# A change to a kernel

A Trainium2 kernel in raw Bass for eight cores. Each change is traced through the code before it is run; then its result is given, and at the end why.

## The inputs

From the reference program:

~~~python
D_MODEL = 1024
BATCH = 8
SEQ = 4096
DEPTH = 4
CHUNK = 64
MEM_TOKENS = 256
N_EVEN = (DEPTH + 1) // 2
N_ODD = DEPTH // 2
HGRN_HEADS = 4
HGRN_DK = 128
HGRN_DV = 128
HGRN_KEY = HGRN_HEADS * HGRN_DK
HGRN_VAL = HGRN_HEADS * HGRN_DV
SSD_HEADS = 8
SSD_HEADDIM = 64
SSD_DINNER = SSD_HEADS * SSD_HEADDIM
SSD_GROUPS = 2
SSD_STATE = 128
SSD_CONV = 4
SSD_CONV_CH = SSD_DINNER + 2 * SSD_GROUPS * SSD_STATE
AB_SPLIT_SIZES = (HGRN_KEY, HGRN_KEY, HGRN_VAL, HGRN_VAL, SSD_DINNER, SSD_CONV_CH, SSD_HEADS)
AB_IN = sum(AB_SPLIT_SIZES)
AB_OUT = HGRN_VAL + SSD_DINNER
CONF_KERNEL = 31
XATTN_HEADS = 4
XATTN_HD = D_MODEL // XATTN_HEADS
D_FF = 4 * D_MODEL
EPS = 1e-6
kernel_name = "hybrid_hgrn2_ssd_conformer_trunk"
def setup_inputs(seed: int = 0) -> dict:
    key = jax.random.key(seed)
    ks = iter(jax.random.split(key, 64))
    f32 = jnp.float32
    def nrm(shape, scale):
        return jax.random.normal(next(ks), shape, f32) * scale
    def gain(shape):
        return 1.0 + 0.02 * jax.random.normal(next(ks), shape, f32)
    D = D_MODEL
    dt0 = jnp.exp(jax.random.uniform(next(ks), (N_EVEN, SSD_HEADS), f32) * (jnp.log(0.1) - jnp.log(0.001)) + jnp.log(0.001))
    return {
        "x": nrm((BATCH, SEQ, D), 1.0),
        "mem": nrm((BATCH, MEM_TOKENS, D), 1.0),
        "mem_norm_w": gain((D,)),
        "norm_mix_w": gain((DEPTH, D)),
        "ab_w_in": nrm((N_EVEN, D, AB_IN), D ** -0.5),
        "hgrn_lb_logits": nrm((N_EVEN, HGRN_KEY), 0.5),
        "hgrn_out_norm_w": gain((N_EVEN, HGRN_VAL)),
        "ssd_conv_w": nrm((N_EVEN, SSD_CONV, SSD_CONV_CH), SSD_CONV ** -0.5),
        "ssd_conv_b": nrm((N_EVEN, SSD_CONV_CH), 0.02),
        "ssd_dt_bias": dt0 + jnp.log(-jnp.expm1(-dt0)),
        "ssd_a_log": jnp.log(jax.random.uniform(next(ks), (N_EVEN, SSD_HEADS), f32, 1.0, 16.0)),
        "ssd_d": gain((N_EVEN, SSD_HEADS)),
        "ssd_norm_w": gain((N_EVEN, SSD_DINNER)),
        "ab_w_out": nrm((N_EVEN, AB_OUT, D), AB_OUT ** -0.5),
        "cv_w_pw1": nrm((N_ODD, D, 2 * D), D ** -0.5),
        "cv_b_pw1": nrm((N_ODD, 2 * D), 0.02),
        "cv_w_dw": nrm((N_ODD, CONF_KERNEL, D), CONF_KERNEL ** -0.5),
        "cv_b_dw": nrm((N_ODD, D), 0.02),
        "cv_ln_w": gain((N_ODD, D)),
        "cv_ln_b": nrm((N_ODD, D), 0.02),
        "cv_w_pw2": nrm((N_ODD, D, D), D ** -0.5),
        "cv_b_pw2": nrm((N_ODD, D), 0.02),
        "norm_xattn_w": gain((DEPTH, D)),
        "xattn_wq": nrm((DEPTH, D, D), D ** -0.5),
        "xattn_wk": nrm((DEPTH, D, D), D ** -0.5),
        "xattn_wv": nrm((DEPTH, D, D), D ** -0.5),
        "xattn_wo": nrm((DEPTH, D, D), D ** -0.5),
        "norm_mlp_w": gain((DEPTH, D)),
        "mlp_w1": nrm((DEPTH, D, D_FF), D ** -0.5),
        "mlp_w2": nrm((DEPTH, D_FF, D), D_FF ** -0.5),
        "final_norm_w": gain((D,)),
    }
~~~

## The kernel

This version passes the check below. Parts that the changes do not touch are left out, as marked.

~~~python
import numpy as np
import concourse.bass as bass
import concourse.mybir as mybir
from concourse.bass_utils import run_bass_kernel_spmd
F32 = mybir.dt.float32
BF16 = mybir.dt.bfloat16
ALU = mybir.AluOpType
AF = mybir.ActivationFunctionType
ENGS = ("pe", "act", "dve", "pool", "sp")
D = 1024
T = 4096
TB = 512
NST = T // TB
KC = 8
MEM = 256
DFF = 4096
EPS = 1e-6
AB_IN = 3592
class Op:
    __slots__ = ("eng", "idx", "fn", "deps", "dma_waits", "signal", "val", "dma_sem")
    def __init__(self, eng, idx, fn):
        self.eng = eng
        self.idx = idx
        self.fn = fn
        self.deps = {}
        self.dma_waits = {}
        self.signal = False
        self.val = 0
        self.dma_sem = None
class Prog:
    def __init__(self, nc):
        self.nc = nc
        self.ops = {e: [] for e in ENGS}
        self.seen = {e: {} for e in ENGS}
        self.seen_dma = {e: {} for e in ENGS}
        self.lastw = {}
        self.readers = {}
        self.dma_sems = {}
        self.dma_last = {}
        self.esem = {}
        self.inherit = {}
        self.bufkeys = {}
        self.read_hook = None
        self.pending = []
        self.out_tokens = []
        self.do_schedule = True
        self.gseq = 0
        self.gseq_c = {}
        self.gseq_d = {}
        self.opclk = {}
        self.dmaclk = {}
        self.dma_prev = {}
    @staticmethod
    def _bufname(k):
        return k[0] if isinstance(k, tuple) else k
    def _record(self, op, tok, reads, writes):
        eng = op.eng
        cc = {}
        cd = {}
        def add(t):
            if t is None:
                return
            if t[0] == "c":
                _, se, si = t
                if se == eng and se == "pe":
                    return
                if cc.get(se, -1) < si:
                    cc[se] = si
            else:
                _, sn, val = t
                if cd.get(sn, 0) < val:
                    cd[sn] = val
# ... lines 73 to 89 left out
        for _, kind, a, b in cands:
# ... lines 91 to 125 left out
    DEF_W = {"pe": 256, "act": 384, "dve": 384, "pool": 512, "sp": 0}
    def op(self, eng, fn, reads=(), writes=(), w=None):
        self.pending.append(("c", eng, None, fn, tuple(reads), tuple(writes), w, False))
        if self.read_hook is not None:
            self.read_hook(reads)
    def dma(self, eng, semname, fn, reads=(), writes=(), w=None, is_out=False):
        self.pending.append(("d", eng, semname, fn, tuple(reads), tuple(writes), w, is_out))
    class _Fake:
        def __init__(self):
            self.call = None
        def __getattr__(self, name):
            def f(*a, **k):
                self.call = (name, a, k)
                return self
            return f
    @staticmethod
    def _fsize(ap):
        n = 1
        for d in ap.shape[1:]:
            n *= d
        return n
    ACT_CLS = None
    def _probe(self, fn, want_cls=False):
        fk = Prog._Fake()
        try:
# ... lines 151 to 179 left out
        kind, eng, _, fn, _, _, w, _ = rec
# ... lines 181 to 197 left out
        self.pending = []
# ... lines 199 to 213 left out
    def _schedule(self, recs):
# ... lines 215 to 219 left out
        for i, r in enumerate(recs):
# ... lines 221 to 230 left out
            for k in r[4]:
                readers.setdefault(k, []).append(i)
            for k in r[5]:
                lastw[k] = i
                readers[k] = []
            preds[i].discard(i)
        lastsem = {}
        for i, r in enumerate(recs):
            if r[0] == "d":
                j = lastsem.get(r[2])
                if j is not None:
                    preds[i].add(j)
                lastsem[r[2]] = i
        succs = [[] for _ in range(n)]
        indeg = [0] * n
        for i in range(n):
            indeg[i] = len(preds[i])
            for j in preds[i]:
                succs[j].append(i)
        durs = [self._dur(r) for r in recs]
        acls = [self._probe(r[3], want_cls=True) if r[1] == "act" and r[0] == "c" else None for r in recs]
        cur_cls = [None]
        blevel = [0.0] * n
# ... lines 254 to 267 left out
        LAT = 0.35
# ... lines 269 to 311 left out
        return order
    def _op_now(self, eng, fn, reads=(), writes=()):
        o = Op(eng, len(self.ops[eng]), fn)
        self.ops[eng].append(o)
        tok = ("c", eng, o.idx)
        self._record(o, tok, reads, writes)
        return tok
    def _dma_now(self, eng, semname, fn, reads=(), writes=()):
        if semname not in self.dma_sems:
            self.dma_sems[semname] = [self.nc.alloc_semaphore("d_" + semname), 0]
        ent = self.dma_sems[semname]
        o = Op(eng, len(self.ops[eng]), fn)
        o.dma_sem = ent[0]
        self.ops[eng].append(o)
        self.dma_prev[semname] = ent[1]
        ent[1] += 16
        tok = ("d", semname, ent[1])
        self._record(o, tok, reads, writes)
        return tok
    def collect(self, bufname):
        assert not self.pending
        best = {}
        for k in self.bufkeys.get(bufname, ()):
            toks = list(self.readers.get(k, {}).values())
            if k in self.lastw:
                toks.append(self.lastw[k])
# ... lines 338 to 346 left out
    def final_wait(self, eng, toks):
        self.flush()
        o = Op(eng, len(self.ops[eng]), None)
        self.ops[eng].append(o)
        for t in toks:
            if t[0] == "c":
                if o.deps.get(t[1], -1) < t[2]:
                    o.deps[t[1]] = t[2]
                    self.ops[t[1]][t[2]].signal = True
            else:
                if o.dma_waits.get(t[1], 0) < t[2]:
                    o.dma_waits[t[1]] = t[2]
    def emit(self):
        nc = self.nc
        for e in ENGS:
            if self.ops[e]:
                self.esem[e] = nc.alloc_semaphore("e_" + e)
# ... lines 364 to 372 left out
        with nc.Block() as block:
            for e in ENGS:
                if not self.ops[e]:
                    continue
                def body(eng, e=e):
                    for o in self.ops[e]:
                        waits = [(self.esem[se], self.ops[se][si].val) for se, si in o.deps.items()]
                        waits += [(self.dma_sems[sn][0], val) for sn, val in o.dma_waits.items()]
                        self.n_wait[e] += len(waits)
                        if o.fn is None:
                            for sem, val in waits:
                                eng.wait_ge(sem, val)
                            continue
                        for sem, val in waits[:-1]:
                            eng.wait_ge(sem, val)
                        ins = o.fn(eng)
                        if waits:
                            ins._wait_ge(*waits[-1])
                        if o.dma_sem is not None:
                            ins.then_inc(o.dma_sem, 16)
                        elif o.signal:
                            ins.then_inc(self.esem[e], 1)
                getattr(block, engobj[e])(body)
class Arena:
    def __init__(self, nc, P, base, size):
        self.nc, self.P = nc, P
        self.base, self.size = base, size
        self.top = 0
        self.live = []
        self.freed = []
        self.uid = 0
    def alloc(self, name, shape, dtype):
        self.P.flush()
        self.uid += 1
        nm = f"{name}_{self.uid}"
        esz = 4 if dtype == F32 else 2
        n = 1
        for s in shape[1:]:
            n *= s
        nbytes = (n * esz + 63) // 64 * 64
        off = self.top
        assert off + nbytes <= self.size, f"SBUF arena overflow allocating {name}: {off + nbytes} > {self.size}"
        self.top += nbytes
        self.peak_top = max(getattr(self, "peak_top", 0), self.top)
        h = self.nc.alloc_sbuf_tensor_at(nm, list(shape), dtype, offset=self.base + off)
        toks = []
        for (fo, fn_, ft) in self.freed:
            if fo < off + nbytes and off < fo + fn_:
                toks.extend(ft)
        if toks:
            self.P.inherit[nm] = toks
        self.live.append((nm, off, nbytes))
        return nm, h.ap()
    def mark(self):
        return (self.top, len(self.live))
    def release(self, mark):
        self.P.flush()
        top, nlive = mark
        for (nm, off, nbytes) in self.live[nlive:]:
# ... lines 432 to 435 left out
        if len(self.freed) > 64:
# ... lines 437 to 444 left out
            self.freed = [(lo, hi - lo, list(allt.values()))]
def _cols(v):
    v = np.asarray(v, np.float32)
    return np.ascontiguousarray(v.reshape(-1, 128).T)
def _rep(v):
    v = np.asarray(v, np.float32).reshape(1, -1)
    return np.ascontiguousarray(np.repeat(v, 128, axis=0))
def pack_consts(inp):
    cols = []
    big = []
    off = {}
    cur = [0]
    def add(name, arr):
        off[name] = (cur[0], arr.shape[1])
        cols.append(arr)
        cur[0] += arr.shape[1]
# ... lines 461 to 466 left out
    for e in range(2):
        add(f"lbl{e}", _cols(inp["hgrn_lb_logits"][e]))
        add(f"onw{e}", _cols(inp["hgrn_out_norm_w"][e]))
        cw = np.asarray(inp["ssd_conv_w"][e], np.float32)
        add(f"scw{e}", np.concatenate([_cols(cw[j]) for j in range(4)], axis=1))
        add(f"scb{e}", _cols(inp["ssd_conv_b"][e]))
        add(f"dtb{e}", _rep(inp["ssd_dt_bias"][e]))
        add(f"alog{e}", _rep(inp["ssd_a_log"][e]))
        big.append((f"dsk{e}", _rep(np.repeat(np.asarray(inp["ssd_d"][e], np.float32), 64))))
        big.append((f"snw{e}", _rep(inp["ssd_norm_w"][e])))
    for o in range(2):
        add(f"bpw1{o}", _cols(inp["cv_b_pw1"][o]))
        wd = np.asarray(inp["cv_w_dw"][o], np.float32)
        add(f"wdw{o}", np.concatenate([_cols(wd[j]) for j in range(31)], axis=1))
        add(f"bdw{o}", _cols(inp["cv_b_dw"][o]))
        add(f"lnw{o}", _cols(inp["cv_ln_w"][o]))
        add(f"lnb{o}", _cols(inp["cv_ln_b"][o]))
        add(f"bpw2{o}", _cols(inp["cv_b_pw2"][o]))
    off["_nsmall"] = (cur[0], 0)
    for name, arr in big:
        add(name, arr)
    return np.ascontiguousarray(np.concatenate(cols, axis=1)), off
def struct_consts():
    p = np.arange(128)[:, None]
    j = np.arange(128)[None, :]
    ident = (p == j).astype(np.float32)
    tri = (p <= j).astype(np.float32)
    scanmask = np.ones((128, 512), np.float32)
    scanmask[:, ::64] = 0.0
    ones = np.ones((128, 128), np.float32)
    arr = np.concatenate([ident, tri, scanmask, ones], axis=1)
    off = {"ident": (0, 128), "tri": (128, 128), "scanmask": (256, 512), "ones": (768, 128)}
    return np.ascontiguousarray(arr), off
WEIGHT_NAMES = ["ab_w_in", "ab_w_out", "cv_w_pw1", "cv_w_pw2", "xattn_wq", "xattn_wk", "xattn_wv",
                "xattn_wo", "mlp_w1", "mlp_w2"]
WEIGHT_SHAPES = {"ab_w_in": [2, 1024, 3592], "ab_w_out": [2, 1024, 1024], "cv_w_pw1": [2, 1024, 2048],
# ... lines 503 to 505 left out
class Builder:
    def __init__(self, nc, coff, soff, ncc, nsc):
        self.nc = nc
        self.P = Prog(nc)
        P = self.P
        self.coff, self.soff = coff, soff
        self.xT = nc.dram_tensor("xT", [D, T], F32, kind="ExternalInput").ap()
        self.memT = nc.dram_tensor("memT", [D, MEM], F32, kind="ExternalInput").ap()
        self.cst_d = nc.dram_tensor("consts", [128, ncc], F32, kind="ExternalInput").ap()
        self.sct_d = nc.dram_tensor("sconsts", [128, nsc], F32, kind="ExternalInput").ap()
        self.W = {n: nc.dram_tensor(n, WEIGHT_SHAPES[n], F32, kind="ExternalInput").ap() for n in WEIGHT_NAMES}
        self.yT = nc.dram_tensor("yT", [D, T], F32, kind="ExternalOutput").ap()
        self.scr = [nc.dram_tensor(f"scr{i}", [D, T], F32, kind="Internal").ap() for i in range(2)]
        total = nc.sbuf_bytes_remaining
        nsm = coff["_nsmall"][0]
        self.cst = nc.alloc_sbuf_tensor("cst", [128, nsm], F32).ap()
        self.sct = nc.alloc_sbuf_tensor("sct", [128, nsc], F32).ap()
        self.ones_bf = nc.alloc_sbuf_tensor("ones_bf", [128, 128], BF16).ap()
        self.ident_bf = nc.alloc_sbuf_tensor("ident_bf", [128, 128], BF16).ap()
        self.mask64 = nc.alloc_sbuf_tensor("mask64", [64, 64], F32).ap()
        self.dv = nc.alloc_sbuf_tensor("derived", [128, 64], F32).ap()
        probe = nc.alloc_sbuf_tensor("arena_probe", [128, 16], F32)
        self.arena_base = nc.lookup_mloc(probe).addr + 64
        self.A = Arena(nc, P, self.arena_base, nc.SBUF_PARTITION_SIZE_BYTES - self.arena_base)
        self.banks = [nc.alloc_psum_tensor(f"ps{i}", [128, 512], F32).ap() for i in range(8)]
        self.bank_i = 0
        self.bfhalf = 0
        self.busy = {}
        self.g_i = 0
        self.gbf_i = 0
        P.read_hook = self._on_reads
        self.wsem = 0
        P.dma("sp", "cst", lambda e: e.dma_start(out=self.cst, in_=self.cst_d[:, 0:nsm]), writes=["cst"])
        P.dma("sp", "sct", lambda e: e.dma_start(out=self.sct, in_=self.sct_d), writes=["sct"])
        so = soff
        P.op("dve", lambda e: e.tensor_copy(out=self.ones_bf, in_=self.S("ones")), reads=["sct"], writes=["ones_bf"])
        P.op("dve", lambda e: e.tensor_copy(out=self.ident_bf, in_=self.S("ident")), reads=["sct"], writes=["ident_bf"])
        P.op("dve", lambda e: e.tensor_copy(out=self.mask64, in_=self.sct[0:64, so["tri"][0]:so["tri"][0] + 64]),
             reads=["sct"], writes=["mask64"])
    def C(self, name, lo=0, n=None):
        o, w = self.coff[name]
        if n is None:
            n = w - lo
        return self.cst[:, o + lo:o + lo + n]
    def S(self, name):
        o, w = self.soff[name]
        return self.sct[:, o:o + w]
    def bank(self):
        i = self.bank_i
        self.bank_i = (i + 1) % 5
        return ("ps", i), self.banks[i]
    def _on_reads(self, reads):
        for k in reads:
            if k in self.busy:
                self.busy[k] -= 1
                if self.busy[k] <= 0:
                    del self.busy[k]
    def gbank(self, n_reads=1):
        for d in range(8):
            i = (self.g_i + d) % 8
            if ("ps", i) not in self.busy:
                self.g_i = (i + 1) % 8
                self.busy[("ps", i)] = n_reads
                return ("ps", i), self.banks[i]
        raise RuntimeError("no free PSUM bank")
    def load_w(self, name, wd, kchunks, ncols, colblk=512, c0=0, defer=False):
        nm, w = self.A.alloc(name, [128, kchunks, ncols], BF16)
        src = wd.rearrange("(k p) n -> p k n", p=128)
        nblk = (ncols + colblk - 1) // colblk
        nk = (kchunks + 7) // 8
        def keys(col_lo, col_hi, k=None):
            bl = range(col_lo // colblk, (col_hi - 1) // colblk + 1)
            if k is None:
                return [(nm, b, kk) for b in bl for kk in range(nk)]
            return [(nm, b, k // 8) for b in bl]
        def issue():
            self._issue_w(nm, w, src, kchunks, ncols, colblk, c0, nblk)
        if defer:
            return w, keys, issue
        issue()
        return w, keys
    def _issue_w(self, nm, w, src, kchunks, ncols, colblk, c0, nblk):
        for b in range(nblk):
            lo = b * colblk
            hi = min(ncols, lo + colblk)
            kstep = max(1, min(kchunks, 8))
            for k0 in range(0, kchunks, kstep):
                self.wsem = (self.wsem + 1) % 8
                self.P.dma("pool", f"w{self.wsem}",
                           lambda e, lo=lo, hi=hi, k0=k0, kstep=kstep: e.dma_start(
                               out=w[:, k0:k0 + kstep, lo:hi], in_=src[:, k0:k0 + kstep, c0 + lo:c0 + hi]),
                           writes=[(nm, b, k0 // kstep)])
    def rms_rstd(self, x, xkey, n, sq, sqn, rstd, rstdn, ncols=TB, bankfn=None):
        P = self.P
        kb, ps = self.bank() if bankfn is None else bankfn(1)
        for c in range(n):
            j = c % 2
            P.op("act", lambda e, c=c, j=j: e.activation(out=sq[:, j, 0:ncols], in_=x[:, c, 0:ncols], func=AF.Square),
                 reads=[xkey(c) if callable(xkey) else xkey], writes=[(sqn, j)])
            P.op("pe", lambda e, c=c, j=j: e.matmul(ps[:, 0:ncols], self.ones_bf, sq[:, j, 0:ncols], start=(c == 0), stop=(c == n - 1)),
                 reads=[(sqn, j), "ones_bf"], writes=[kb])
        P.op("act", lambda e: e.activation(out=rstd[:, 0:ncols], in_=ps[:, 0:ncols], func=AF.Ln, scale=1.0 / (n * 128), bias=EPS),
             reads=[kb], writes=[rstdn])
        P.op("act", lambda e: e.activation(out=rstd[:, 0:ncols], in_=rstd[:, 0:ncols], func=AF.Exp, scale=-0.5),
             reads=[rstdn], writes=[rstdn])
    def make_h(self, x, xkey, gain, rstd, rstdn, hT, hTn, ncols=TB):
        for c in range(KC):
            self.P.op("dve", lambda e, c=c: e.scalar_tensor_tensor(
                out=hT[:, c, 0:ncols], in0=x[:, c, 0:ncols], scalar=gain[:, c:c + 1], in1=rstd[:, 0:ncols],
                op0=ALU.mult, op1=ALU.mult), reads=[xkey, rstdn, "cst"], writes=[(hTn, c)])
    def proj(self, ps, kb, w, wkeys, col, hT, hTn, ncols=TB, m=128):
        for k in range(KC):
            self.P.op("pe", lambda e, k=k: e.matmul(ps[0:m, 0:ncols], w[:, k, col:col + m], hT[:, k, 0:ncols],
                                                     start=(k == 0), stop=(k == KC - 1)),
                      reads=wkeys(col, col + m) + [(hTn, k)], writes=[kb])
    def xstore(self, st, c, buf, bufname, sem):
        d = self.dst[c * 128:(c + 1) * 128, st * TB:(st + 1) * TB]
        self.P.dma("sp", sem, lambda e: e.dma_start(out=d, in_=buf), reads=[bufname], writes=[("dr", self.dst_id, st, c)],
                   is_out=(self.dst_id == "y"))
    def begin_stage(self, src, src_id, dst, dst_id):
        self.src, self.src_id, self.dst, self.dst_id = src, src_id, dst, dst_id
        self.mark = self.A.mark()
    def end_stage(self):
        self.peak = getattr(self, "peak", {})
        self.A.release(self.mark)
    def xload_keys(self, st):
        return [("dr", self.src_id, st, c) for c in range(KC)]
    def stage_mlp(self, l, src, src_id, dst, dst_id):
        P, A = self.P, self.A
# ... lines 635 to 637 left out
        xn, xin = A.alloc("xin", [128, KC, TB], F32)
        hn, hT = A.alloc("hT", [128, KC, TB], BF16)
        hidn, hid = A.alloc("hid", [128, 32, TB], BF16)
        sqn, sq = A.alloc("sq", [128, 2, TB], BF16)
        rn, rstd = A.alloc("rstd", [128, TB], F32)
# ... lines 643 to 647 left out
        def ld(st):
            P.dma("sp", "xin0", lambda e, st=st: e.dma_start(out=xin, in_=srcv[:, :, st * TB:(st + 1) * TB]),
                  reads=self.xload_keys(st), writes=[xn])
        ld(0)
        for st in range(NST):
# ... lines 653 to 679 left out
    def stage_final(self, src, src_id, dst, dst_id):
        P, A = self.P, self.A
        self.begin_stage(src, src_id, dst, dst_id)
        xn, xin = A.alloc("xin", [128, 2, KC, TB], F32)
        sqn, sq = A.alloc("sq", [128, 2, TB], BF16)
        rn, rstd = A.alloc("rstd", [128, TB], F32)
        gain = self.C("g_fin")
        srcv = src.rearrange("(c p) t -> p c t", p=128)
        for st in range(NST):
# ... lines 689 to 698 left out
    def stage_xattn(self, l, src, src_id, dst, dst_id):
        P, A = self.P, self.A
# ... lines 701 to 705 left out
        sqn, sq = A.alloc("sq", [128, 2, TB], BF16)
        rn, rstd = A.alloc("rstd", [128, TB], F32)
# ... lines 708 to 715 left out
        self.rms_rstd(mem, mn_, KC, sq, sqn, rstd, rn, ncols=MEM)
# ... lines 717 to 732 left out
        xn, xin = A.alloc("xin", [128, 2, KC, TB], F32)
        hT2 = [A.alloc(f"hT{i}", [128, KC, TB], BF16) for i in range(2)]
# ... lines 735 to 744 left out
        def ld(st):
            b = st % 2
            P.dma("sp", f"xin{b}", lambda e: e.dma_start(out=xin[:, b], in_=srcv[:, :, st * TB:(st + 1) * TB]),
                  reads=self.xload_keys(st), writes=[(xn, b)])
        ld(0)
        for st in range(NST):
# ... lines 751 to 789 left out
            for o in range(KC):
# ... lines 791 to 794 left out
                P.op("dve", lambda e, ps=ps, j=j, o=o, xb=xb: e.tensor_tensor(out=xr[:, j, :], in0=ps, in1=xb[:, o, :], op=ALU.add),
                     reads=[kb, (xn, b)], writes=[(xrn, j)])
                self.xstore(st, o, xr[:, j, :], (xrn, j), f"xrs{j}")
        self.end_stage()
    def stage_conf(self, l, src, src_id, dst, dst_id):
        P, A = self.P, self.A
        o_ = l // 2
        self.begin_stage(src, src_id, dst, dst_id)
        w1, k1 = self.load_w("pw1", self.W["cv_w_pw1"][o_], 8, 2 * D)
        w2, k2 = self.load_w("pw2", self.W["cv_w_pw2"][o_], 8, D)
        NPE = 18
        dgn, dg = A.alloc("diag", [128, NPE * KC, 128], BF16)
        wdw = self.C(f"wdw{o_}")
        for i in range(NPE * KC):
            if i % 2 == 0:
                P.op("dve", lambda e, i=i: e.tensor_scalar(out=dg[:, i, :], in0=self.S("ident"), scalar1=wdw[:, i:i + 1], scalar2=None,
                                                           op0=ALU.mult), reads=["sct", "cst"], writes=[(dgn, i)])
            else:
                P.op("act", lambda e, i=i: e.activation(out=dg[:, i, :], in_=self.S("ident"), func=AF.Copy, scale=wdw[:, i:i + 1]),
                     reads=["sct", "cst"], writes=[(dgn, i)])
        xn, xin = A.alloc("xin", [128, 2, KC, TB], F32)
        hT2 = [A.alloc(f"hT{i}", [128, KC, TB], BF16) for i in range(2)]
        sqn, sq = A.alloc("sq", [128, 2, TB], BF16)
        rn, rstd = A.alloc("rstd", [128, TB], F32)
        ub2 = [A.alloc(f"ubuf{i}", [128, KC, 30 + TB], BF16) for i in range(2)]
        sgn, sg = A.alloc("sig", [128, 2, TB], BF16)
        vbn, vb = A.alloc("vbuf", [128, KC, TB], F32)
        can, cacc = A.alloc("cacc", [128, 4, TB], F32)
        mnn, mean = A.alloc("mean", [128, TB], F32)
        r2n, rs2 = A.alloc("rs2", [128, TB], F32)
        sT2 = [A.alloc("sT", [128, KC, TB], BF16)] * 2
        xrn, xr = A.alloc("xr", [128, 2, TB], F32)
        gain = self.C(f"g_mix{l}")
        bpw1 = self.C(f"bpw1{o_}")
        bdw = self.C(f"bdw{o_}")
        lnw = self.C(f"lnw{o_}")
        lnb = self.C(f"lnb{o_}")
        bpw2 = self.C(f"bpw2{o_}")
        srcv = src.rearrange("(c p) t -> p c t", p=128)
        for c in range(KC):
            P.op("pool", lambda e, c=c: e.memset(ub2[0][1][:, c, 0:30], 0.0), writes=[(ub2[0][0], c)])
        xri = 0
        def ld(st):
            b = st % 2
            P.dma("sp", f"xin{b}", lambda e: e.dma_start(out=xin[:, b], in_=srcv[:, :, st * TB:(st + 1) * TB]),
                  reads=self.xload_keys(st), writes=[(xn, b)])
        ld(0)
        for st in range(NST):
            b = st % 2
            if st + 1 < NST:
                ld(st + 1)
            xb = xin[:, b]
            (hn, hT), (un, ub), (sTn, sT) = hT2[b], ub2[b], sT2[b]
            (unp, ubp) = ub2[1 - b]
            self.rms_rstd(xb, (xn, b), KC, sq, sqn, rstd, rn)
            self.make_h(xb, (xn, b), gain, rstd, rn, hT, hn)
            for c in range(KC):
                kg, psg = self.bank()
                self.proj(psg, kg, w1, k1, D + c * 128, hT, hn)
                j = c % 2
                P.op("act", lambda e, c=c, j=j, psg=psg: e.activation(out=sg[:, j, :], in_=psg, func=AF.Sigmoid,
                                                                      bias=bpw1[:, KC + c:KC + c + 1]),
                     reads=[kg, "cst"], writes=[(sgn, j)])
                ka, psa = self.bank()
                self.proj(psa, ka, w1, k1, c * 128, hT, hn)
                if st > 0:
                    P.op("pool", lambda e, c=c, ub=ub, ubp=ubp: e.tensor_copy(out=ub[:, c, 0:30], in_=ubp[:, c, TB:TB + 30]),
                         reads=[(unp, c)], writes=[(un, c)])
                P.op("dve", lambda e, c=c, j=j, psa=psa, ub=ub: e.scalar_tensor_tensor(
                    out=ub[:, c, 30:30 + TB], in0=psa, scalar=bpw1[:, c:c + 1], in1=sg[:, j, :], op0=ALU.add, op1=ALU.mult),
                    reads=[ka, (sgn, j), "cst"], writes=[(un, c)])
            for g4 in range(KC // 4):
                cs4 = range(g4 * 4, g4 * 4 + 4)
                pbs = {}
                for c in cs4:
                    kb, ps = self.bank()
                    pbs[c] = (kb, ps)
                    for j in range(NPE):
                        P.op("pe", lambda e, c=c, j=j, ps=ps, ub=ub: e.matmul(ps, dg[:, j * KC + c, :], ub[:, c, j:j + TB],
                                                                      start=(j == 0), stop=(j == NPE - 1)),
                             reads=[(dgn, j * KC + c), (un, c)], writes=[kb])
                for c in cs4:
                    aj = c % 4
                    P.op("dve", lambda e, c=c, aj=aj, ub=ub: e.tensor_scalar(out=cacc[:, aj, :], in0=ub[:, c, NPE:NPE + TB],
                                                                      scalar1=wdw[:, NPE * KC + c:NPE * KC + c + 1], scalar2=None, op0=ALU.mult),
                         reads=[(un, c), "cst"], writes=[(can, aj)])
                for j in range(NPE + 1, 31):
                    for c in cs4:
                        aj = c % 4
                        P.op("dve", lambda e, c=c, j=j, aj=aj, ub=ub: e.scalar_tensor_tensor(out=cacc[:, aj, :], in0=ub[:, c, j:j + TB],
                                                                                      scalar=wdw[:, j * KC + c:j * KC + c + 1], in1=cacc[:, aj, :],
                                                                                      op0=ALU.mult, op1=ALU.add),
                             reads=[(un, c), (can, aj), "cst"], writes=[(can, aj)])
                for c in cs4:
                    aj = c % 4
                    kb, ps = pbs[c]
                    P.op("dve", lambda e, c=c, aj=aj, ps=ps: e.scalar_tensor_tensor(out=vb[:, c, :], in0=ps, scalar=bdw[:, c:c + 1], in1=cacc[:, aj, :],
                                                                                    op0=ALU.add, op1=ALU.add),
                         reads=[kb, (can, aj), "cst"], writes=[(vbn, c)])
            km, psm = self.bank()
            for c in range(KC):
                P.op("pe", lambda e, c=c, psm=psm: e.matmul(psm, self.S("ones"), vb[:, c, :], start=(c == 0), stop=(c == KC - 1)),
                     reads=[(vbn, c), "sct"], writes=[km])
            P.op("act", lambda e, psm=psm: e.activation(out=mean, in_=psm, func=AF.Copy, scale=1.0 / D), reads=[km], writes=[mnn])
            for c in range(KC):
                P.op("dve", lambda e, c=c: e.tensor_tensor(out=vb[:, c, :], in0=vb[:, c, :], in1=mean, op=ALU.subtract),
                     reads=[(vbn, c), mnn], writes=[(vbn, c)])
            self.rms_rstd(vb, lambda c: (vbn, c), KC, sq, sqn, rs2, r2n)
            for c in range(KC):
                P.op("dve", lambda e, c=c: e.tensor_tensor(out=vb[:, c, :], in0=vb[:, c, :], in1=rs2, op=ALU.mult),
                     reads=[(vbn, c), r2n], writes=[(vbn, c)])
                P.op("act", lambda e, c=c, sT=sT: e.activation(out=sT[:, c, :], in_=vb[:, c, :], func=AF.Silu,
                                                        scale=lnw[:, c:c + 1], bias=lnb[:, c:c + 1]),
                     reads=[(vbn, c), "cst"], writes=[(sTn, c)])
            for o in range(KC):
                kb, ps = self.bank()
                self.proj(ps, kb, w2, k2, o * 128, sT, sTn)
                j = xri % 2
                xri += 1
                P.op("dve", lambda e, ps=ps, j=j, o=o, xb=xb: e.scalar_tensor_tensor(
                    out=xr[:, j, :], in0=ps, scalar=bpw2[:, o:o + 1], in1=xb[:, o, :], op0=ALU.add, op1=ALU.add),
                    reads=[kb, (xn, b), "cst"], writes=[(xrn, j)])
                self.xstore(st, o, xr[:, j, :], (xrn, j), f"xrs{j}")
        self.end_stage()
    def stage_mixer(self, l, src, src_id, dst, dst_id):
        P, A = self.P, self.A
# ... lines 921 to 923 left out
        NHC = TBm // 64
        NQ = TBm // 128
# ... lines 926 to 963 left out
        xn, xin = A.alloc("xin", [128, KC, TBm], F32)
        hT2 = [A.alloc(f"hT{i}", [128, KC, TBm], BF16) for i in range(2)]
        sqn, sq = A.alloc("sq", [128, 2, TBm], BF16)
        sqhn, sqh = A.alloc("sqh", [128, 2, TBm], BF16)
        rn, rstd = A.alloc("rstd", [128, TBm], F32)
# ... lines 969 to 971 left out
        TS = []
# ... lines 973 to 1001 left out
        tri = self.S("tri")
        ones_f = self.S("ones")
        scanmask = self.S("scanmask")[:, 0:TBm]
# ... lines 1005 to 1009 left out
        def inter(*gens):
            gens = list(gens)
            while gens:
                for g in list(gens):
                    try:
                        next(g)
                        yield
                    except StopIteration:
                        gens.remove(g)
        def rolling(genfns, width):
            pending = list(genfns)
            active = []
            while pending or active:
                while pending and len(active) < width:
                    active.append(pending.pop(0)())
                for g in list(active):
                    try:
                        next(g)
                        yield
                    except StopIteration:
                        active.remove(g)
        def seq(*gens):
            for g in gens:
                for _ in g:
                    yield
        def ld(st):
            P.dma("sp", "xin0", lambda e, st=st: e.dma_start(out=xin, in_=srcv[:, :, st * TBm:(st + 1) * TBm]),
                  reads=[("dr", src_id, st // 2, c) for c in range(KC)], writes=[xn])
# ... lines 1038 to 1181 left out
        def ssd_chunk(st, q):
# ... lines 1183 to 1186 left out
            S_ = sets[si_]
# ... lines 1188 to 1381 left out
        for st in range(NSTm):
# ... lines 1383 to 1389 left out
def build_program(stages, ncc, nsc, coff, soff):
    nc = bass.Bass("TRN2", target_bir_lowering=False)
    B = Builder(nc, coff, soff, ncc, nsc)
# ... lines 1393 to 1400 left out
        kind = stg[0]
# ... lines 1402 to 1412 left out
    B.P.flush()
    B.P.final_wait("sp", B.P.out_tokens)
    B.P.emit()
    return nc, B
FULL_STAGES = []
# ... lines 1418 to 1439 left out
def kernel(**inputs):
    return run(inputs)
~~~

## The check

Each version is built for the chip and then run in the instruction-level simulator with its race detector on. The run must end, and the outputs must be finite and agree with the reference within bounds. A version can fail by a data race, a semaphore race, a deadlock, NaN or inf, wrong values, a read of memory that it has not written, or a refusal by the build. The simulator fills memory that was never written with NaN and refuses most reads of bytes that still belong to an earlier tile. The race detector takes semaphore waits and drains, with what follows from them, as order. Queue order serves between TensorE's matmuls and transposes, except in the row-tile case below; on another engine it does not order a compute instruction's write after an earlier compute instruction's read, whatever the distance. It also counts as data races, when nothing orders them, two engines on one PSUM bank and 32-partition quadrant, reads included; two matmuls from different row tiles of one tiling mode into one bank and quadrant; and two Pool instructions in which different Q7 cores both read or both write the same 16 partitions, the cores being counted from each operand's start partition. A wait on an engine's compute instruction covers its earlier compute instructions. Most reads of SBUF or PSUM bytes last written under another tensor's name are refused, padding included.

## Change 1, to the kernel above

~~~diff
--- before.py
+++ after.py
@@ -16,6 +16,9 @@
 DFF = 4096
 EPS = 1e-6
 AB_IN = 3592
+UH = 30
+UW = UH + T
+RW = TB + 28
 class Op:
     __slots__ = ("eng", "idx", "fn", "deps", "dma_waits", "signal", "val", "dma_sem")
     def __init__(self, eng, idx, fn):
@@ -128,8 +131,8 @@
         self.pending.append(("c", eng, None, fn, tuple(reads), tuple(writes), w, False))
         if self.read_hook is not None:
             self.read_hook(reads)
-    def dma(self, eng, semname, fn, reads=(), writes=(), w=None, is_out=False):
-        self.pending.append(("d", eng, semname, fn, tuple(reads), tuple(writes), w, is_out))
+    def dma(self, eng, semname, fn, reads=(), writes=(), w=None, is_out=False, n=1):
+        self.pending.append(("d", eng, (semname, n), fn, tuple(reads), tuple(writes), w, is_out))
     class _Fake:
         def __init__(self):
             self.call = None
@@ -237,10 +240,10 @@
         lastsem = {}
         for i, r in enumerate(recs):
             if r[0] == "d":
-                j = lastsem.get(r[2])
+                j = lastsem.get(r[2][0])
                 if j is not None:
                     preds[i].add(j)
-                lastsem[r[2]] = i
+                lastsem[r[2][0]] = i
         succs = [[] for _ in range(n)]
         indeg = [0] * n
         for i in range(n):
@@ -317,6 +320,7 @@
         self._record(o, tok, reads, writes)
         return tok
     def _dma_now(self, eng, semname, fn, reads=(), writes=()):
+        semname, count = semname
         if semname not in self.dma_sems:
             self.dma_sems[semname] = [self.nc.alloc_semaphore("d_" + semname), 0]
         ent = self.dma_sems[semname]
@@ -324,7 +328,7 @@
         o.dma_sem = ent[0]
         self.ops[eng].append(o)
         self.dma_prev[semname] = ent[1]
-        ent[1] += 16
+        ent[1] += 16 * count
         tok = ("d", semname, ent[1])
         self._record(o, tok, reads, writes)
         return tok
@@ -386,12 +390,14 @@
                         for sem, val in waits[:-1]:
                             eng.wait_ge(sem, val)
                         ins = o.fn(eng)
+                        group = ins if isinstance(ins, list) else [ins]
                         if waits:
-                            ins._wait_ge(*waits[-1])
+                            group[0]._wait_ge(*waits[-1])
                         if o.dma_sem is not None:
-                            ins.then_inc(o.dma_sem, 16)
+                            for one in group:
+                                one.then_inc(o.dma_sem, 16)
                         elif o.signal:
-                            ins.then_inc(self.esem[e], 1)
+                            group[-1].then_inc(self.esem[e], 1)
                 getattr(block, engobj[e])(body)
 class Arena:
     def __init__(self, nc, P, base, size):
@@ -477,7 +483,9 @@
     for o in range(2):
         add(f"bpw1{o}", _cols(inp["cv_b_pw1"][o]))
         wd = np.asarray(inp["cv_w_dw"][o], np.float32)
-        add(f"wdw{o}", np.concatenate([_cols(wd[j]) for j in range(31)], axis=1))
+        wpad = np.concatenate([wd, np.zeros((1, D), np.float32)], axis=0)
+        wpad = wpad.reshape(8, 4, KC, 4, 32)
+        add(f"wdw{o}", np.ascontiguousarray(wpad.transpose(1, 4, 2, 3, 0)).reshape(128, KC * 32))
         add(f"bdw{o}", _cols(inp["cv_b_dw"][o]))
         add(f"lnw{o}", _cols(inp["cv_ln_w"][o]))
         add(f"lnb{o}", _cols(inp["cv_ln_b"][o]))
@@ -494,8 +502,9 @@
     scanmask = np.ones((128, 512), np.float32)
     scanmask[:, ::64] = 0.0
     ones = np.ones((128, 128), np.float32)
-    arr = np.concatenate([ident, tri, scanmask, ones], axis=1)
-    off = {"ident": (0, 128), "tri": (128, 128), "scanmask": (256, 512), "ones": (768, 128)}
+    id32 = (p % 32 == np.arange(32)[None, :]).astype(np.float32)
+    arr = np.concatenate([ident, tri, scanmask, ones, id32], axis=1)
+    off = {"ident": (0, 128), "tri": (128, 128), "scanmask": (256, 512), "ones": (768, 128), "id32": (896, 32)}
     return np.ascontiguousarray(arr), off
 WEIGHT_NAMES = ["ab_w_in", "ab_w_out", "cv_w_pw1", "cv_w_pw2", "xattn_wq", "xattn_wk", "xattn_wv",
                 "xattn_wo", "mlp_w1", "mlp_w2"]
@@ -515,6 +524,7 @@
         self.sct_d = nc.dram_tensor("sconsts", [128, nsc], F32, kind="ExternalInput").ap()
         self.W = {n: nc.dram_tensor(n, WEIGHT_SHAPES[n], F32, kind="ExternalInput").ap() for n in WEIGHT_NAMES}
         self.yT = nc.dram_tensor("yT", [D, T], F32, kind="ExternalOutput").ap()
+        self.ud = nc.dram_tensor("uconv", [D, UW], BF16, kind="Internal").ap()
         self.scr = [nc.dram_tensor(f"scr{i}", [D, T], F32, kind="Internal").ap() for i in range(2)]
         total = nc.sbuf_bytes_remaining
         nsm = coff["_nsmall"][0]
@@ -802,27 +812,28 @@
         self.begin_stage(src, src_id, dst, dst_id)
         w1, k1 = self.load_w("pw1", self.W["cv_w_pw1"][o_], 8, 2 * D)
         w2, k2 = self.load_w("pw2", self.W["cv_w_pw2"][o_], 8, D)
-        NPE = 18
-        dgn, dg = A.alloc("diag", [128, NPE * KC, 128], BF16)
         wdw = self.C(f"wdw{o_}")
-        for i in range(NPE * KC):
-            if i % 2 == 0:
-                P.op("dve", lambda e, i=i: e.tensor_scalar(out=dg[:, i, :], in0=self.S("ident"), scalar1=wdw[:, i:i + 1], scalar2=None,
-                                                           op0=ALU.mult), reads=["sct", "cst"], writes=[(dgn, i)])
-            else:
-                P.op("act", lambda e, i=i: e.activation(out=dg[:, i, :], in_=self.S("ident"), func=AF.Copy, scale=wdw[:, i:i + 1]),
-                     reads=["sct", "cst"], writes=[(dgn, i)])
+        dgn, dg = A.alloc("taps", [128, KC * 32, 32], BF16)
+        for c in range(KC):
+            P.op("dve", lambda e, c=c: e.tensor_tensor(
+                out=dg[:, c * 32:(c + 1) * 32, :], in0=self.S("id32")[:, None, :].to_broadcast([128, 32, 32]),
+                in1=wdw[:, c * 32:(c + 1) * 32].unsqueeze(2).to_broadcast([128, 32, 32]), op=ALU.mult),
+                reads=["sct", "cst"], writes=[(dgn, c)])
         xn, xin = A.alloc("xin", [128, 2, KC, TB], F32)
         hT2 = [A.alloc(f"hT{i}", [128, KC, TB], BF16) for i in range(2)]
         sqn, sq = A.alloc("sq", [128, 2, TB], BF16)
         rn, rstd = A.alloc("rstd", [128, TB], F32)
-        ub2 = [A.alloc(f"ubuf{i}", [128, KC, 30 + TB], BF16) for i in range(2)]
+        NU = 4
+        un, ub = A.alloc("ubuf", [128, NU, TB], BF16)
+        NR = 4
+        Rn, R = A.alloc("taprows", [128, NR, 4, RW], BF16)
+        zn, zpad = A.alloc("zpad", [128, KC, 32], BF16)
         sgn, sg = A.alloc("sig", [128, 2, TB], BF16)
-        vbn, vb = A.alloc("vbuf", [128, KC, TB], F32)
-        can, cacc = A.alloc("cacc", [128, 4, TB], F32)
+        vb2 = [A.alloc(f"vbuf{i}", [128, KC, TB], F32) for i in range(2)]
+        vsn, vs = A.alloc("vsum", [128, TB], F32)
         mnn, mean = A.alloc("mean", [128, TB], F32)
         r2n, rs2 = A.alloc("rs2", [128, TB], F32)
-        sT2 = [A.alloc("sT", [128, KC, TB], BF16)] * 2
+        sTn, sT = A.alloc("sT", [128, KC, TB], BF16)
         xrn, xr = A.alloc("xr", [128, 2, TB], F32)
         gain = self.C(f"g_mix{l}")
         bpw1 = self.C(f"bpw1{o_}")
@@ -831,21 +842,32 @@
         lnb = self.C(f"lnb{o_}")
         bpw2 = self.C(f"bpw2{o_}")
         srcv = src.rearrange("(c p) t -> p c t", p=128)
-        for c in range(KC):
-            P.op("pool", lambda e, c=c: e.memset(ub2[0][1][:, c, 0:30], 0.0), writes=[(ub2[0][0], c)])
+        udv = self.ud.rearrange("(c p) t -> p c t", p=128)
+        P.op("pool", lambda e: e.memset(zpad, 0.0), writes=[zn])
+        P.dma("sp", "uw0", lambda e: e.dma_start(out=udv[:, :, 0:UH], in_=zpad[:, :, 0:UH]), reads=[zn],
+              writes=[("u", c, -1) for c in range(KC)])
+        P.op("pool", lambda e: e.memset(R[96:128, :, :, RW - 1:RW], 0.0), writes=[(Rn, i) for i in range(NR)])
         xri = 0
         def ld(st):
             b = st % 2
             P.dma("sp", f"xin{b}", lambda e: e.dma_start(out=xin[:, b], in_=srcv[:, :, st * TB:(st + 1) * TB]),
                   reads=self.xload_keys(st), writes=[(xn, b)])
+        def tap_rows(c, st):
+            r0 = c * 128
+            t0 = st * TB
+            out = []
+            for s in range(4):
+                n = RW - s // 3
+                out.append((s, n, self.ud[r0:r0 + 128, t0 + s:t0 + s + n].rearrange("(g p) t -> p g t", p=32)))
+            return out
         ld(0)
+        gi = 0
         for st in range(NST):
             b = st % 2
             if st + 1 < NST:
                 ld(st + 1)
             xb = xin[:, b]
-            (hn, hT), (un, ub), (sTn, sT) = hT2[b], ub2[b], sT2[b]
-            (unp, ubp) = ub2[1 - b]
+            (hn, hT), (vbn, vb) = hT2[b], vb2[b]
             self.rms_rstd(xb, (xn, b), KC, sq, sqn, rstd, rn)
             self.make_h(xb, (xn, b), gain, rstd, rn, hT, hn)
             for c in range(KC):
@@ -857,54 +879,45 @@
                      reads=[kg, "cst"], writes=[(sgn, j)])
                 ka, psa = self.bank()
                 self.proj(psa, ka, w1, k1, c * 128, hT, hn)
-                if st > 0:
-                    P.op("pool", lambda e, c=c, ub=ub, ubp=ubp: e.tensor_copy(out=ub[:, c, 0:30], in_=ubp[:, c, TB:TB + 30]),
-                         reads=[(unp, c)], writes=[(un, c)])
-                P.op("dve", lambda e, c=c, j=j, psa=psa, ub=ub: e.scalar_tensor_tensor(
-                    out=ub[:, c, 30:30 + TB], in0=psa, scalar=bpw1[:, c:c + 1], in1=sg[:, j, :], op0=ALU.add, op1=ALU.mult),
-                    reads=[ka, (sgn, j), "cst"], writes=[(un, c)])
-            for g4 in range(KC // 4):
-                cs4 = range(g4 * 4, g4 * 4 + 4)
-                pbs = {}
-                for c in cs4:
-                    kb, ps = self.bank()
-                    pbs[c] = (kb, ps)
-                    for j in range(NPE):
-                        P.op("pe", lambda e, c=c, j=j, ps=ps, ub=ub: e.matmul(ps, dg[:, j * KC + c, :], ub[:, c, j:j + TB],
-                                                                      start=(j == 0), stop=(j == NPE - 1)),
-                             reads=[(dgn, j * KC + c), (un, c)], writes=[kb])
-                for c in cs4:
-                    aj = c % 4
-                    P.op("dve", lambda e, c=c, aj=aj, ub=ub: e.tensor_scalar(out=cacc[:, aj, :], in0=ub[:, c, NPE:NPE + TB],
-                                                                      scalar1=wdw[:, NPE * KC + c:NPE * KC + c + 1], scalar2=None, op0=ALU.mult),
-                         reads=[(un, c), "cst"], writes=[(can, aj)])
-                for j in range(NPE + 1, 31):
-                    for c in cs4:
-                        aj = c % 4
-                        P.op("dve", lambda e, c=c, j=j, aj=aj, ub=ub: e.scalar_tensor_tensor(out=cacc[:, aj, :], in0=ub[:, c, j:j + TB],
-                                                                                      scalar=wdw[:, j * KC + c:j * KC + c + 1], in1=cacc[:, aj, :],
-                                                                                      op0=ALU.mult, op1=ALU.add),
-                             reads=[(un, c), (can, aj), "cst"], writes=[(can, aj)])
-                for c in cs4:
-                    aj = c % 4
-                    kb, ps = pbs[c]
-                    P.op("dve", lambda e, c=c, aj=aj, ps=ps: e.scalar_tensor_tensor(out=vb[:, c, :], in0=ps, scalar=bdw[:, c:c + 1], in1=cacc[:, aj, :],
-                                                                                    op0=ALU.add, op1=ALU.add),
-                         reads=[kb, (can, aj), "cst"], writes=[(vbn, c)])
+                ui = gi % NU
+                ri = gi % NR
+                gi += 1
+                P.op("dve", lambda e, c=c, j=j, psa=psa, ui=ui: e.scalar_tensor_tensor(
+                    out=ub[:, ui, :], in0=psa, scalar=bpw1[:, c:c + 1], in1=sg[:, j, :], op0=ALU.add, op1=ALU.mult),
+                    reads=[ka, (sgn, j), "cst"], writes=[(un, ui)])
+                P.dma("sp", f"uw{ui}", lambda e, c=c, ui=ui, st=st: e.dma_start(
+                    out=self.ud[c * 128:(c + 1) * 128, UH + st * TB:UH + (st + 1) * TB], in_=ub[:, ui, :]),
+                    reads=[(un, ui)], writes=[("u", c, st)])
+                P.dma("sp", f"ur{ri}", lambda e, c=c, ri=ri, st=st: [
+                    e.dma_start(out=R[32 * s:32 * (s + 1), ri, :, 0:n], in_=v) for s, n, v in tap_rows(c, st)],
+                    reads=[("u", c, st), ("u", c, st - 1)],
+                    writes=[(Rn, ri)], n=4, w=4.0)
+                kb, ps = self.bank()
+                P.op("pe", lambda e, c=c, ri=ri, ps=ps: [
+                    e.matmul(ps[32 * g:32 * (g + 1), :], dg[:, c * 32 + g * 8 + m, :], R[:, ri, g, 4 * m:4 * m + TB],
+                             start=(m == 0), stop=(m == 7)) for m in range(8) for g in range(4)],
+                    reads=[(dgn, c), (Rn, ri)], writes=[kb], w=12 * TB)
+                P.op("act", lambda e, c=c, ps=ps, vb=vb: e.activation(out=vb[:, c, :], in_=ps, func=AF.Identity, bias=bdw[:, c:c + 1]),
+                     reads=[kb, "cst"], writes=[(vbn, c)])
+                if c == 1:
+                    P.op("pool", lambda e, vb=vb: e.tensor_tensor(out=vs, in0=vb[:, 0, :], in1=vb[:, 1, :], op=ALU.add),
+                         reads=[(vbn, 0), (vbn, 1)], writes=[vsn])
+                elif c > 1:
+                    P.op("pool", lambda e, c=c, vb=vb: e.tensor_tensor(out=vs, in0=vs, in1=vb[:, c, :], op=ALU.add),
+                         reads=[vsn, (vbn, c)], writes=[vsn])
             km, psm = self.bank()
-            for c in range(KC):
-                P.op("pe", lambda e, c=c, psm=psm: e.matmul(psm, self.S("ones"), vb[:, c, :], start=(c == 0), stop=(c == KC - 1)),
-                     reads=[(vbn, c), "sct"], writes=[km])
+            P.op("pe", lambda e, psm=psm: e.matmul(psm, self.S("ones"), vs, start=True, stop=True),
+                 reads=[vsn, "sct"], writes=[km])
             P.op("act", lambda e, psm=psm: e.activation(out=mean, in_=psm, func=AF.Copy, scale=1.0 / D), reads=[km], writes=[mnn])
             for c in range(KC):
-                P.op("dve", lambda e, c=c: e.tensor_tensor(out=vb[:, c, :], in0=vb[:, c, :], in1=mean, op=ALU.subtract),
+                P.op("dve", lambda e, c=c, vb=vb: e.tensor_tensor(out=vb[:, c, :], in0=vb[:, c, :], in1=mean, op=ALU.subtract),
                      reads=[(vbn, c), mnn], writes=[(vbn, c)])
-            self.rms_rstd(vb, lambda c: (vbn, c), KC, sq, sqn, rs2, r2n)
+            self.rms_rstd(vb, lambda c, vbn=vbn: (vbn, c), KC, sq, sqn, rs2, r2n)
             for c in range(KC):
-                P.op("dve", lambda e, c=c: e.tensor_tensor(out=vb[:, c, :], in0=vb[:, c, :], in1=rs2, op=ALU.mult),
+                P.op("dve", lambda e, c=c, vb=vb: e.tensor_tensor(out=vb[:, c, :], in0=vb[:, c, :], in1=rs2, op=ALU.mult),
                      reads=[(vbn, c), r2n], writes=[(vbn, c)])
-                P.op("act", lambda e, c=c, sT=sT: e.activation(out=sT[:, c, :], in_=vb[:, c, :], func=AF.Silu,
-                                                        scale=lnw[:, c:c + 1], bias=lnb[:, c:c + 1]),
+                P.op("act", lambda e, c=c, vb=vb: e.activation(out=sT[:, c, :], in_=vb[:, c, :], func=AF.Silu,
+                                                               scale=lnw[:, c:c + 1], bias=lnb[:, c:c + 1]),
                      reads=[(vbn, c), "cst"], writes=[(sTn, c)])
             for o in range(KC):
                 kb, ps = self.bank()
~~~

### Trace

1. Hunks, in order.
- Constants: `UH = 30`, `UW = 4126`, `RW = 540`.
- `dma` gains `n`; the record holds `(semname, n)`; `lastsem` is keyed by `r[2][0]`; `_dma_now` adds `16 * count`.
- `emit`: `fn` may return a list; the last wait goes on `group[0]`, each DMA increments by 16, a compute signal goes on `group[-1]`.
- `wdw` repacked to [128, 256] with a zero 32nd tap; `id32` added at column 896.
- New DRAM tensor `uconv` [1024, 4126] bf16.
- `dg` becomes [128, 256, 32]; new buffers `ub` (4 slots), `R` [128, 4, 4, 540], `zpad`, `vb2`, `vs`; `cacc` removed.
- Zero pad DMA on `uw0`; Pool memset of `R[96:128, :, :, 539]`.
- Loop: u goes to `uconv` on `uw{ui}`, returns as four DMAs on `ur{ri}`, then 32 matmuls, an ACT evacuation, a Pool sum, one mean matmul.

2. Left out. `_record`, `flush`, `_dur`, `_probe`, most of `_schedule` and `release` are not printed; nothing is assumed about them beyond their keys.

3. Does the packing give the reference taps? `wpad.reshape(8, 4, KC, 4, 32)` has axes (m, s, c, g, p), with tap 4m+s and channel c·128+g·32+p. `transpose(1, 4, 2, 3, 0)` gives partition s·32+p and column c·32+g·8+m. So `dg[s·32+p, c·32+g·8+m, q]` is w[4m+s, ch] where p = q. `R[32s+p, ri, g, t]` is `ud[r0+g·32+p, t0+s+t]`. The matmul reads `R[:, ri, g, 4m:4m+512]`, so out[q, t] sums w[4m+s]·ud[ch, t0+t+4m+s]. The old code read `ub[:, c, j:j+TB]` with a 30-column history, which equals `ud` column t0+t+j. The indices agree for j = 0..30, and tap 31 has weight zero.

4. Bounds of `tap_rows`. For s = 0..2, n = 540; for s = 3, n = 539. The last column read is t0+541 for s = 2 and s = 3. At st = 7, t0 = 3584, giving 4125 = UW−1, in range. Block st is written to columns 30+t0 to t0+541. Columns t0 to t0+29 come from block st−1, or from the pad at st = 0. Both writers are in `reads=[("u", c, st), ("u", c, st - 1)]`, with key −1 written by the pad DMA. Every `uconv` byte read has a keyed writer.

5. Column 539 of partitions 96..127. At m = 7 the matmul reads columns 28..539. The s = 3 DMA writes 0..538 only. The memset fills column 539 for all four slots and four g under name `R`, keyed `(Rn, i)`. Zero weight times zero is finite, and no later write touches it.

6. That memset on Pool starts at partition 96, after `memset(zpad)` on partitions 0..127 of another tensor. The check counts cores from each operand's start partition. Core 0 then writes partitions 96..111 of `R`, while core 6 wrote 96..111 of `zpad`. Is that the two-core Pool race? The bytes are in different tensors, and the printed rule does not say whether a byte overlap is required. The keys `zn` and `(Rn, i)` are disjoint, so no wait is printed between them. This stays open as a possible data race. The `vs` adds all start at partition 0 and chain through `vsn`; `_record` skips same-engine order for PE only.

7. Waits on the grouped DMA. Earlier waits are standalone `eng.wait_ge` before the group, and the last is on `group[0]`. The Trainium skill, DMA: Bandwidth & Descriptors, states that DMA waits happen on the issuing sequencer before dispatch, so DMAs 1..3 issue after it. Each adds 16. For `ur0`, gi = 0 gives 64, gi = 4 gives 128, gi = 60 gives 1024. The PE waits for the full multiple of 64, which needs all four. The next group on `ur{ri}` writes `(Rn, ri)`, so it follows the PE reader of the previous group, which followed the full count. No partial sum meets that wait.

8. `uw0` sharing. The pad DMA gives 16 and gi = 0 gives 32. The gi = 0 write has keys `(un, 0)` and `("u", 0, 0)`, with no data edge to the pad DMA. Could both be in flight while something waits for 16? The `ur0` group needs `("d","uw0",16)` and `("d","uw0",32)`, and `cd` keeps the maximum, 32, which is exact. The `ur1` group reads `("u", 1, -1)`, token uw0 = 16. Either `seen_dma` drops it, or `dma_prev` has already put a wait for 16 ahead of the second DMA. `self.dma_prev[semname] = ent[1]` stores 16 for this purpose, but its use is in unprinted lines. If `ur1` were scheduled before `ur0`, a wait at 16 could be ambiguous without it. `lastsem` orders the two issues. Later `uw{ui}` reuse is chained by the DVE write of `(un, ui)`, which follows the previous DMA's read.

9. The second conformer stage reuses `uconv`. Its pad write and block writes carry the same `("u", c, st)` keys, so they follow the first stage's readers through `readers`/`lastw`, which live on `Prog`.

10. The 32 matmuls in one bank. Each has K = 128, M = 32, N = 512, output partitions 32g..32g+31. These are column tiles of the same row tile. The Trainium skill, PSUM — Partial Sum Buffer, states that `first_mm` clears bits per bank and quadrant and that groups in different quadrants are independent. At m = 0 the four starts clear four separate quadrants; m = 1..7 accumulate. It also allows column tiles into one bank. The g = 3 output starts at 96, among the positions the Trainium skill, TensorE: Matmul & The Clock Gate, lists; it mentions a quadrant 3 bug only in the `xbus_sel` table. The signal on `group[-1]` covers all 32, since matmuls complete in order. Operands are both bf16.

11. Bank rotation. Three banks per c over five: c = 0 uses 0, 1, 2; c = 1 uses 3, 4, 0. Each bank has one reader engine (ACT, DVE, ACT) keyed by `kb` before reuse. No second engine shares a bank unordered.

12. New operands. The `dg` build has both inputs at partition 0 with zero-stride broadcasts. Pool adds touch SBUF fp32 only. `Identity` with a pointer bias reads PSUM on ACT. DMAs are bf16 to bf16 on SP, with runs of 1080 bytes. The removed Pool history copies took only `(unp, c)` edges with them.

13. SBUF per partition, in bytes. w1 32768, w2 16384, dg 16384, xin 32768, hT 16384, sq 2048, rstd 2048, ub 4096, R 17280, zpad 512, sg 2048, vb2 32768, vs 2048, mean 2048, rs2 2048, sT 8192, xr 4096: total 193920. The old stage totals 193472. The growth is 448 bytes; `cst` grows by 64 and `sct` by 128, which shifts the arena base for all stages by about 192 bytes. With about 208 KiB usable less about 8 KiB of constants, roughly 10 KiB remain here; the other stages' totals cannot be formed.

14. Weighing. Indices, bounds, written bytes, semaphore counts and PSUM groups all close. Open and only possible: the Pool memset at partition 96 (step 6), the builder's acceptance of a column tile at 96, and list returns in the unprinted probe. The riskiest new access is the PE read of `R[:, ri, g, 28:540]`, closed by `n=4` with `ent[1] += 16 * count` and the column-539 memset. The forecast is a pass.

Verdict before the run: it passes the check (chance of passing: 62 in 100).

### Result

The version failed with a data race.

~~~text
RaceCondition: Serialization hazard (Pool instruction with Q7 core 6 writing SBUF partitions 96-111 then Pool instruction with Q7 core 0 writing SBUF partitions 96-111): the earlier instruction is Pool instruction #301 and engine Pool is only synchronized with Pool instructions through #274 when the current instruction issues; two Q7 cores both reading, or both writing, the same 16 SBUF partitions at the same time can corrupt data and hang the Pool engine (seen on trn2 hardware). Make the Pool engine wait for the earlier instruction's completion before it issues the current one.
Earlier instruction:
I-61804 :  PL Memset out=[dt.bfloat16@zpad_109_151_set:[[256, 128], [1, 256]]] mode=Const constant=0  update:S[e_pool]++1
Current instruction:
I-61805 :  PL Memset wait:S[e_pe]>=1803 out=[dt.bfloat16@taprows_108_150_set+829979:[[8640, 32], [540, 16]]] mode=Const constant=0  update:S[e_pool]++1
~~~

## Trying a fix

Step 6 found this fault: core 6 in Pool instruction #301 fills `zpad`, core 0 in the current memset fills `R[96:128]`, both writing partitions 96-111, with Pool synchronized only through #274. The second memset must start at partition 0, so core numbers match.

~~~diff
--- before.py
+++ after.py
@@ -847,5 +847,5 @@
         P.dma("sp", "uw0", lambda e: e.dma_start(out=udv[:, :, 0:UH], in_=zpad[:, :, 0:UH]), reads=[zn],
               writes=[("u", c, -1) for c in range(KC)])
-        P.op("pool", lambda e: e.memset(R[96:128, :, :, RW - 1:RW], 0.0), writes=[(Rn, i) for i in range(NR)])
+        P.op("pool", lambda e: e.memset(R[:, :, :, RW - 1:RW], 0.0), writes=[(Rn, i) for i in range(NR)])
         xri = 0
         def ld(st):
~~~

Both memsets now cover partitions 0-127 from partition 0, as the `vs` adds do, so each core keeps its own 16 partitions. Column 539 of partitions 0-95 gains a write that the tap DMAs overwrite; `(Rn, ri)` orders them after the memset. No count or space total changes. The remaining risk is a fault hidden behind the first: the shared `uw0` count or the grouped DMAs and matmuls, whose handling rests partly on left-out lines. Chance of passing: 77 in 100.

The patched version passed the check.

The pass confirms the cause: with both memsets starting at partition 0, each core keeps its own 16 partitions, so the patch cures the fault though it was not run on a chip. No order is added and nothing of the change is given up; the tap DMAs rewrite column 539 of partitions 0-95. "must start at partition 0" is too strong: a Pool wait for the first memset would also serve.

## Why change 1 failed

The check's rule decides: cores are counted from each operand's start partition, and two different cores writing the same 16 partitions unordered is a race. No byte overlap is needed. The old memsets of `ub2[0][1][:, c, 0:30]` all started at partition 0, so each partition group kept one core.

This kernel was not run on a chip. The message reports corruption and hangs seen on trn2. Consecutive Pool instructions are no barrier between the Q7 cores, so program order alone does not order the two memsets.

The trace in hindsight. Step 6 found the pair, the cores and the missing wait, then left it open: "the printed rule does not say whether a byte overlap is required". The rule is worded in partitions ("both write the same 16 partitions"), with no condition on bytes or tensors, so it applied as printed. Step 14 filed it under "Open and only possible" and forecast a pass.

Step 13 is miscounted: with each `ubuf` rounded up to 8704 bytes by `alloc`, the old stage totals 199680 bytes, not 193472, so the stage shrinks by 5760 bytes. Step 2 calls `_record` not printed, yet its opening lines are printed and step 6 rests on them. Step 11 omits the bank that `rms_rstd` takes before c = 0, and `bank_i` runs on from earlier stages, so its bank numbers are not established by the printed lines. Step 12's 1080 bytes holds for s = 0..2 only; s = 3 moves 1078. Step 12 also says that the removed history copies took only `(unp, c)` edges with them, but they wrote `(un, c)` as well.

The patched version differs from the failing one in a single line, so the `uw0` sharing of step 8, the column tile at 96 and the list returns all stand in it, and it passed the check with them.

To carry over. When a change adds or alters a Pool instruction, count its cores from each operand's start partition and compare them with the other Pool instructions that no wait separates from it. If different cores both read or both write the same 16 partitions and no wait or drain orders the two, the check reports a race even across different tensors.
